# A change to a kernel

A Trainium2 kernel in Tile. Each change is traced through the code before it is run; then its result is given, and at the end why.

## The inputs

From the reference program:

~~~python
D_MODEL = 1024
BATCH = 1
SEQ = 256
DEPTH = 2
CHUNK = 64
N_A_LAYERS = DEPTH // 2
N_B_LAYERS = DEPTH - N_A_LAYERS
N_DENSE_FFN = (DEPTH + 1) // 2
N_MOE_FFN = DEPTH // 2
DEEPNORM_ALPHA = (2.0 * DEPTH) ** 0.25
DEEPNORM_BETA = (8.0 * DEPTH) ** -0.25
LN_EPS = 1e-5
RET_HEADS = 4
RET_QK_DIM = D_MODEL // RET_HEADS
RET_V_WIDTH = 2 * D_MODEL
RET_V_DIM = RET_V_WIDTH // RET_HEADS
RET_IN_WIDTH = 2 * D_MODEL + 2 * RET_V_WIDTH
ROPE_BASE = 10000.0
SB_HEADS = 16
SB_HEAD_DIM = D_MODEL // SB_HEADS
SB_QBLOCK = 128
D_FF = 2816
N_EXPERTS = 8
TOP_K = 2
D_EXPERT = 3584
kernel_name = "retention_stickbreaking_yoco_moe_deepnorm"
_drawn_inputs = setup_inputs
def setup_inputs(seed: int = 0) -> dict:
    key = jax.random.key(seed)
    ks = jax.random.split(key, 20)
    f32 = jnp.float32
    beta = DEEPNORM_BETA
    def nrm(k, shape, fan_in, gain=1.0):
        return jax.random.normal(k, shape, f32) * (fan_in ** -0.5) * gain
    x = jax.random.normal(ks[0], (BATCH, SEQ, D_MODEL), f32)
    ret_w_in = jnp.concatenate([
        nrm(ks[1], (N_A_LAYERS, D_MODEL, 2 * D_MODEL), D_MODEL),
        nrm(ks[2], (N_A_LAYERS, D_MODEL, RET_V_WIDTH), D_MODEL, beta),
        nrm(ks[3], (N_A_LAYERS, D_MODEL, RET_V_WIDTH), D_MODEL),
    ], axis=-1)
    ret_w_out = nrm(ks[4], (N_A_LAYERS, RET_V_WIDTH, D_MODEL), RET_V_WIDTH, beta)
    sb_w_kv = jnp.concatenate([
        nrm(ks[5], (D_MODEL, D_MODEL), D_MODEL),
        nrm(ks[6], (D_MODEL, D_MODEL), D_MODEL, beta),
    ], axis=-1)
    sb_w_q = nrm(ks[7], (N_B_LAYERS, D_MODEL, D_MODEL), D_MODEL)
    sb_w_out = nrm(ks[8], (N_B_LAYERS, D_MODEL, D_MODEL), D_MODEL, beta)
    ln_mix_g = 1.0 + 0.02 * jax.random.normal(ks[9], (DEPTH, D_MODEL), f32)
    ln_mix_b = 0.02 * jax.random.normal(ks[10], (DEPTH, D_MODEL), f32)
    ln_ffn_g = 1.0 + 0.02 * jax.random.normal(ks[11], (DEPTH, D_MODEL), f32)
    ln_ffn_b = 0.02 * jax.random.normal(ks[12], (DEPTH, D_MODEL), f32)
    ffn_w_in = nrm(ks[13], (N_DENSE_FFN, D_MODEL, 2 * D_FF), D_MODEL, beta)
    ffn_w_out = nrm(ks[14], (N_DENSE_FFN, D_FF, D_MODEL), D_FF, beta)
    moe_w_router = nrm(ks[15], (N_MOE_FFN, D_MODEL, N_EXPERTS), D_MODEL)
    moe_w_in = nrm(ks[16], (N_MOE_FFN, N_EXPERTS, D_MODEL, 2 * D_EXPERT), D_MODEL, beta)
    moe_w_out = nrm(ks[17], (N_MOE_FFN, N_EXPERTS, D_EXPERT, D_MODEL), D_EXPERT, beta)
    return {"x": x, "ret_w_in": ret_w_in, "ret_w_out": ret_w_out, "sb_w_kv": sb_w_kv,
            "sb_w_q": sb_w_q, "sb_w_out": sb_w_out, "ln_mix_g": ln_mix_g, "ln_mix_b": ln_mix_b,
            "ln_ffn_g": ln_ffn_g, "ln_ffn_b": ln_ffn_b, "ffn_w_in": ffn_w_in, "ffn_w_out": ffn_w_out,
            "moe_w_router": moe_w_router, "moe_w_in": moe_w_in, "moe_w_out": moe_w_out}
def setup_inputs(seed=0):
    import zlib
    import numpy as np
    out = dict(_drawn_inputs(seed))
    spreads = {}
    factors = {}
    for name, (base, spread) in spreads.items():
        noise = np.random.default_rng([zlib.crc32(name.encode()), seed]).standard_normal(out[name].shape)
        drawn = base * np.exp(spread * noise) if base else spread * noise
        out[name] = __import__('jax').numpy.asarray(drawn.astype(out[name].dtype))
    for name, factor in factors.items():
        out[name] = (out[name] * factor).astype(out[name].dtype)
    return out
~~~

## The kernel

This version passes the check below.

~~~python
import math
from contextlib import ExitStack
import numpy as np
import concourse.bass as bass
import concourse.tile as tile
from concourse import mybir
from concourse.bass import ds
from concourse._compat import with_exitstack
F32 = mybir.dt.float32
FR = mybir.dt.float32r
BF = mybir.dt.bfloat16
I32 = mybir.dt.int32
AF = mybir.ActivationFunctionType
OP = mybir.AluOpType
AX = mybir.AxisListType
PSUM = bass.MemoryType.PSUM
P = 128
S = 256
D = 1024
KD = D // P
ALPHA = 4.0 ** 0.25
EPS = 1e-5
RH = 4
DFF = 2816
NE = 8
DE = 3584
NF = DE // 512
SBH = 16
NEG = -1e30
C_ID = 0
C_U = 128
C_ONE = 256
C_NU = 384
C_NO = 512
C_MASK = 640
C_IOTA = 768
C_LT = 896
C_W = 960
R_COS = 0
R_SIN = 256
R_DEC = 512
R_W = 512 + RH * 384
def _constants():
    p = np.arange(128)
    ca = np.zeros((128, C_W), np.float32)
    ca[:, C_ID:C_ID + 128] = np.eye(128)
    ca[:, C_U:C_U + 128] = p[:, None] <= p[None, :]
    ca[:, C_ONE:C_ONE + 128] = 1.0
    ca[:, C_NU:C_NU + 128] = -1.0 * (p[:, None] >= p[None, :])
    ca[:, C_NO:C_NO + 128] = -1.0
    ca[:, C_MASK:C_MASK + 128] = np.where(p[:, None] >= p[None, :], NEG, 0.0)
    ca[:, C_IOTA:C_IOTA + 128] = p[None, :] + 1
    e = np.arange(8)
    ca[:, C_LT:C_LT + 64] = (e[None, :] < e[:, None]).reshape(1, 64)
    cr = np.zeros((128, R_W), np.float32)
    f = np.float32
    inv = (f(1.0) / (f(10000.0) ** (np.arange(0, 256, 2, dtype=f) / f(256)))).astype(f)
    ang = (np.arange(S, dtype=f)[None, :] * inv[:, None]).astype(f)
    cr[:, R_COS:R_COS + 256] = np.cos(ang)
    cr[:, R_SIN:R_SIN + 256] = np.sin(ang)
    n = np.arange(S)
    for h in range(RH):
        lg = math.log(1.0 - 2.0 ** (-5.0 - h))
        dec = np.exp(lg * np.abs(n[:, None] - n[None, :])) / 16.0
        dec = np.where((n[:, None] // 64) <= (n[None, :] // 64), dec, 0.0)
        o = R_DEC + h * 384
        cr[:, o:o + 256] = dec[:128]
        cr[:, o + 256:o + 384] = dec[128:, 128:]
    return ca, cr
def bcast_rows(row):
    return bass.AP(tensor=row.tensor, offset=row.offset, ap=[[0, P], [1, D]])
@with_exitstack
def trunk_kernel(ctx, tc, x, ret_w_in, ret_w_out, sb_w_kv, sb_w_q, sb_w_out, ln_mix_g, ln_mix_b,
                 ln_ffn_g, ln_ffn_b, ffn_w_in, ffn_w_out, moe_w_router, moe_w_in, moe_w_out,
                 const_a, const_r, out):
    nc = tc.nc
    consts = ctx.enter_context(tc.tile_pool(name="consts", bufs=1))
    raws = ctx.enter_context(tc.tile_pool(name="raws", bufs=3))
    hls = ctx.enter_context(tc.tile_pool(name="hls", bufs=3))
    res = ctx.enter_context(tc.tile_pool(name="res", bufs=1))
    small = ctx.enter_context(tc.tile_pool(name="small", bufs=4))
    psa = ctx.enter_context(tc.tile_pool(name="psa", bufs=2, space=PSUM))
    psw = ctx.enter_context(tc.tile_pool(name="psw", bufs=4, space=PSUM))
    cnt = [0]
    def nm(s):
        cnt[0] += 1
        return f"{s}{cnt[0]}"
    raw_pools = [raws, raws, raws]
    raw_i = [0]
    def raw_tile():
        pool = raw_pools[raw_i[0] % len(raw_pools)]
        raw_i[0] += 1
        return pool.tile([P, 4096], F32, tag="raw", name=nm("raw"))
    def load_cols(parts):
        r = raw_tile()
        w = sum(n for _, _, n in parts)
        v = r[:, :KD * w].rearrange("p (k f) -> p k f", k=KD)
        o = 0
        for ap, c0, n in parts:
            nc.sync.dma_start(v[:, :, o:o + n], ap[:, c0:c0 + n].rearrange("(k p) f -> p k f", p=P))
            o += n
        return v
    def load_rows(ap, r0, n):
        r = raw_tile()
        v = r[:, :n * 8].rearrange("p (k f) -> p k f", f=D)
        nc.sync.dma_start(v, ap[r0:r0 + n, :].rearrange("(k p) f -> p k f", p=P))
        return v
    def split(v):
        a, b = v.shape[1], v.shape[2]
        h = hls.tile([P, 2048], FR, tag="wh", name=nm("wh"))
        lo = hls.tile([P, 2048], FR, tag="wl", name=nm("wl"))
        hv = h[:, :a * b].rearrange("p (a b) -> p a b", a=a)
        lv = lo[:, :a * b].rearrange("p (a b) -> p a b", a=a)
        nc.scalar.copy(hv, v)
        nc.vector.tensor_sub(lv, v, hv.bitcast(F32))
        return hv, lv
    def wtile(name="pw"):
        return psw.tile([P, 512], F32, tag="pw", name=nm(name))
    def split_psum(p, h, lo):
        nc.scalar.copy(h, p)
        nc.vector.tensor_sub(lo, p, h.bitcast(F32))
    def mm3(o, sh, sl, mh, ml, first, last):
        nc.tensor.matmul(o, sl, mh, start=first, stop=False)
        nc.tensor.matmul(o, sh, mh, start=False, stop=False)
        nc.tensor.matmul(o, sh, ml, start=False, stop=last)
    ca = consts.tile([P, C_W], F32, name="ca")
    nc.scalar.dma_start(ca, const_a)
    ident = ca[:, C_ID:C_ID + 128]
    xctx = ExitStack()
    xtp = xctx.enter_context(tc.tile_pool(name="xtp", bufs=1))
    xT_h = xtp.tile([P, KD, S], FR, name="xT_h")
    xT_l = xtp.tile([P, KD, S], FR, name="xT_l")
    def transpose_x(src, t, dh, dl):
        for j in range(KD // 4):
            p = wtile("pt")
            pv = p.rearrange("p (k n) -> p k n", k=4)
            for k in range(4):
                kk = j * 4 + k
                nc.tensor.transpose(pv[:, k, :], src[:, kk * P:(kk + 1) * P], ident)
            split_psum(pv, dh[:, j * 4:j * 4 + 4, t * P:(t + 1) * P],
                       dl[:, j * 4:j * 4 + 4, t * P:(t + 1) * P])
    def new_x(name):
        return [res.tile([P, D], F32, tag=f"x{t}", name=f"{name}{t}", bufs=1) for t in range(2)]
    xs = new_x("x")
    for t in range(2):
        nc.sync.dma_start(xs[t], x[0, t * P:(t + 1) * P, :])
    def load_gb(g_row, b_row):
        g = res.tile([P, D], F32, tag="ln_g", name=nm("lng"))
        b = res.tile([P, D], F32, tag="ln_b", name=nm("lnb"))
        nc.gpsimd.dma_start(g, bcast_rows(g_row))
        nc.gpsimd.dma_start(b, bcast_rows(b_row))
        return g, b
    neghalf = consts.tile([P, 1], F32, name="neghalf")
    nc.gpsimd.memset(neghalf, -0.5)
    def rstd_of(stats, n, w):
        mv = small.tile([P, 2], F32, tag="mv", name=nm("mv"))
        nc.vector.bn_aggr(mv, stats)
        rs = small.tile([P, 1], F32, tag="rs", name=nm("rs"))
        nc.gpsimd.tensor_scalar(rs, mv[:, 1:2], EPS, None, OP.add)
        nc.gpsimd.tensor_tensor(rs, rs, neghalf, OP.pow)
        return mv, rs
    def ln_tile(xt, halves, gb):
        st = small.tile([P, 2, 6], F32, tag="st", name=nm("st"))
        for n in range(2):
            xv = xt[:, n * 512:(n + 1) * 512]
            if halves is not None:
                nc.vector.scalar_tensor_tensor(xv, xv, ALPHA, halves[n], OP.mult, OP.add)
            nc.vector.bn_stats(st[:, n, :], xv)
        mv, rs = rstd_of(st, 2, D)
        for n in range(2):
            sl = slice(n * 512, (n + 1) * 512)
            nc.vector.scalar_tensor_tensor(xt[:, sl], xt[:, sl], mv[:, 0:1], gb[0][:, sl], OP.subtract, OP.mult)
            nc.vector.scalar_tensor_tensor(xt[:, sl], xt[:, sl], rs, gb[1][:, sl], OP.mult, OP.add)
    def gemm_tok(v, dst, halves_rows=2, tiles=(0, 1)):
        hl = [split(v[:, i * 4:(i + 1) * 4, :]) for i in range(2)]
        for t in tiles:
            for k in range(KD):
                h, lo = hl[k // 4]
                mm3(dst[t], xT_h[:, k, t * P:(t + 1) * P], xT_l[:, k, t * P:(t + 1) * P],
                    h[:, k % 4, :], lo[:, k % 4, :], k == 0, k == KD - 1)
    def gemm_feat(v, dst):
        for i in range(2):
            h, lo = split(v[:, :, i * 256:(i + 1) * 256])
            for b in range(2):
                o = dst[i][:, b, :]
                for k in range(KD):
                    sl = slice(b * P, (b + 1) * P)
                    nc.tensor.matmul(o, lo[:, k, sl], xT_h[:, k, :], start=(k == 0), stop=False)
                    nc.tensor.matmul(o, h[:, k, sl], xT_h[:, k, :], start=False, stop=False)
                    nc.tensor.matmul(o, h[:, k, sl], xT_l[:, k, :], start=False, stop=(k == KD - 1))
    def gemm_out(v, a_h, a_l, accs, first, last, tile_major=False):
        kk = v.shape[1]
        hl = [split(v[:, i * 2:i * 2 + 2, :]) for i in range(kk // 2)]
        steps = [(t, k) for t in range(2) for k in range(kk)] if tile_major else \
                [(t, k) for i in range(kk // 2) for t in range(2) for k in (2 * i, 2 * i + 1)]
        for t, k in steps:
            h, lo = hl[k // 2]
            for n in range(2):
                sl = slice(n * 512, (n + 1) * 512)
                mm3(accs[t][:, n, :], a_h[:, k, t * P:(t + 1) * P], a_l[:, k, t * P:(t + 1) * P],
                    h[:, k % 2, sl], lo[:, k % 2, sl], first and k == 0, last and k == kk - 1)
    def new_acc(name):
        return [psa.tile([P, 2, 512], F32, tag="acc", name=nm(name)) for _ in range(2)]
    def split_T(src, dh, dl, t):
        p = wtile("pT")
        pv = p.rearrange("p (k n) -> p k n", k=4)
        nk = src.shape[1] // P
        for k in range(nk):
            nc.tensor.transpose(pv[:, k, :], src[:, k * P:(k + 1) * P], ident)
        split_psum(pv[:, :nk, :], dh[:, :nk, t * P:(t + 1) * P], dl[:, :nk, t * P:(t + 1) * P])
    w_in, w_o = ret_w_in[0], ret_w_out[0]
    with tc.tile_pool(name="ret", bufs=1) as rp, tc.tile_pool(name="ret2", bufs=2) as rp2:
        cr = rp.tile([P, R_W], F32, name="cr")
        nc.scalar.dma_start(cr, const_r)
        for t in range(2):
            transpose_x(xs[t], t, xT_h, xT_l)
        cos = cr[:, R_COS:R_COS + 256].rearrange("p (o n) -> p o n", o=1).to_broadcast((P, 2, S))
        sin = cr[:, R_SIN:R_SIN + 256].rearrange("p (o n) -> p o n", o=1).to_broadcast((P, 2, S))
        qk, vv, gg, oo = {}, {}, {}, {}
        def do_qk(h):
            v = load_cols([(w_in, h * 256, 256), (w_in, D + h * 256, 256)])
            dst = [wtile("pq").rearrange("p (b n) -> p b n", b=2) for _ in range(2)]
            gemm_feat(v, dst)
            r = []
            for i in range(2):
                a = rp.tile([P, 2, S], F32, tag="ra", name=nm("ra"))
                b = rp.tile([P, 2, S], F32, tag="rb", name=nm("rb"))
                nc.vector.tensor_mul(a, dst[i], cos)
                nc.vector.tensor_mul(b, dst[i], sin)
                o = rp.tile([P, 2, S], F32, tag=f"rot{i}", name=nm("rot"))
                nc.gpsimd.tensor_sub(o[:, 0, :], a[:, 0, :], b[:, 1, :])
                nc.gpsimd.tensor_add(o[:, 1, :], a[:, 1, :], b[:, 0, :])
                r.append(o)
            st = rp.tile([P, 384], F32, tag="st", name=nm("st"))
            ps = wtile("ps")
            for m in range(2):
                o = ps[:, 0:256] if m == 0 else ps[:, 256:384]
                for i in range(2):
                    nc.tensor.matmul(o, r[1][:, i, m * P:(m + 1) * P], r[0][:, i, m * P:S],
                                     start=(i == 0), stop=(i == 1))
            nc.vector.tensor_mul(st, ps[:, :384], cr[:, R_DEC + h * 384:R_DEC + (h + 1) * 384])
            qk[h] = st
        def do_v(h):
            v = load_cols([(w_in, 2 * D + h * 512, 512)])
            dst = [wtile("pv") for _ in range(2)]
            gemm_tok(v, dst)
            vs = rp.tile([P, 2, 512], F32, tag="v", name=nm("v"))
            for t in range(2):
                nc.scalar.copy(vs[:, t, :], dst[t])
            vv[h] = vs
        def do_g(h):
            v = load_cols([(w_in, 4 * D + h * 512, 512)])
            dst = [wtile("pg") for _ in range(2)]
            gemm_tok(v, dst)
            gs = rp.tile([P, 2, 512], F32, tag="g", name=nm("g"))
            for t in range(2):
                nc.scalar.activation(gs[:, t, :], dst[t], AF.Silu)
            gg[h] = gs
        def do_o(h):
            st, vs, gs = qk[h], vv[h], gg[h]
            oh = rp2.tile([P, 4, S], FR, tag="oh", name=nm("oh"))
            ol = rp2.tile([P, 4, S], FR, tag="ol", name=nm("ol"))
            for t in range(2):
                po = wtile("po")
                if t == 0:
                    nc.tensor.matmul(po, st[:, 0:128], vs[:, 0, :], start=True, stop=True)
                else:
                    nc.tensor.matmul(po, st[:, 128:256], vs[:, 0, :], start=True, stop=False)
                    nc.tensor.matmul(po, st[:, 256:384], vs[:, 1, :], start=False, stop=True)
                bs = small.tile([P, 1, 6], F32, tag="bs", name=nm("bs"))
                nc.vector.bn_stats(bs[:, 0, :], po)
                mv, rs = rstd_of(bs, 1, 512)
                nc.vector.scalar_tensor_tensor(gs[:, t, :], po, mv[:, 0:1], gs[:, t, :], OP.subtract, OP.mult)
                nc.scalar.activation(gs[:, t, :], gs[:, t, :], AF.Copy, scale=rs)
                split_T(gs[:, t, :], oh, ol, t)
            oo[h] = (oh, ol)
        accs = None
        def do_w(h):
            v = load_rows(w_o, h * 512, 512)
            gemm_out(v, oo[h][0], oo[h][1], accs, h == 0, h == RH - 1, tile_major=(h == RH - 1))
        gb = load_gb(ln_mix_g[0], ln_mix_b[0])
        accs = new_acc("racc")
        for h in range(RH):
            do_qk(h)
            do_v(h)
            if h > 0:
                do_w(h - 1)
            do_g(h)
            do_o(h)
        do_w(RH - 1)
        for t in range(2):
            ln_tile(xs[t], [accs[t][:, n, :] for n in range(2)], gb)
            transpose_x(xs[t], t, xT_h, xT_l)
    fw_in, fw_out = ffn_w_in[0], ffn_w_out[0]
    with tc.tile_pool(name="ffn", bufs=2) as fp:
        gb = load_gb(ln_ffn_g[0], ln_ffn_b[0])
        accs = new_acc("facc")
        pend = None
        NJ = 6
        for j in range(NJ):
            n = 512 if j < 5 else 256
            hs = fp.tile([P, 2, 512], F32, tag="hs", name=nm("hs"))
            if j < 5:
                pg = [wtile("pg") for _ in range(2)]
                pu = [wtile("pu") for _ in range(2)]
                gemm_tok(load_cols([(fw_in, j * 512, 512)]), pg)
                gemm_tok(load_cols([(fw_in, DFF + j * 512, 512)]), pu)
                gv, uv = pg, pu
            else:
                pgu = [wtile("pgu") for _ in range(2)]
                gemm_tok(load_cols([(fw_in, j * 512, 256), (fw_in, DFF + j * 512, 256)]), pgu)
                gv = [q[:, 0:256] for q in pgu]
                uv = [q[:, 256:512] for q in pgu]
            for t in range(2):
                nc.scalar.activation(hs[:, t, :n], gv[t][:, :n], AF.Silu)
                nc.vector.tensor_mul(hs[:, t, :n], hs[:, t, :n], uv[t][:, :n])
            if pend is not None:
                gemm_out(load_rows(fw_out, pend[2], 512), pend[0], pend[1], accs, pend[2] == 0, False)
            hh = fp.tile([P, 4, S], FR, tag="hh", name=nm("hh"))
            hl = fp.tile([P, 4, S], FR, tag="hl", name=nm("hl"))
            for t in range(2):
                split_T(hs[:, t, :n], hh, hl, t)
            pend = (hh, hl, j * 512)
        gemm_out(load_rows(fw_out, pend[2], 256), pend[0], pend[1], accs, False, True, tile_major=True)
        for t in range(2):
            ln_tile(xs[t], [accs[t][:, n, :] for n in range(2)], gb)
            transpose_x(xs[t], t, xT_h, xT_l)
    with tc.tile_pool(name="sb", bufs=1) as sp, tc.tile_pool(name="sb2", bufs=2) as sp2:
        gb = load_gb(ln_mix_g[1], ln_mix_b[1])
        neg_u = sp.tile([P, P], FR, name="neg_u")
        neg_o = sp.tile([P, P], FR, name="neg_o")
        idb = sp.tile([P, P], BF, name="idb")
        mkb = sp.tile([P, P], BF, name="mkb")
        nc.vector.tensor_copy(neg_u, ca[:, C_NU:C_NU + 128])
        nc.vector.tensor_copy(neg_o, ca[:, C_NO:C_NO + 128])
        nc.vector.tensor_copy(idb, ident)
        nc.vector.tensor_copy(mkb, ca[:, C_MASK:C_MASK + 128])
        vs = sp.tile([P, 2, D], F32, name="sbv")
        qT, kT, oT = {}, {}, {}
        def do_sv(c):
            dst = [wtile("pv") for _ in range(2)]
            gemm_tok(load_cols([(sb_w_kv, D + c * 512, 512)]), dst)
            for t in range(2):
                nc.scalar.copy(vs[:, t, c * 512:(c + 1) * 512], dst[t])
        def do_feat(w, c, tag, scale, store):
            dst = [wtile("pf").rearrange("p (b n) -> p b n", b=2) for _ in range(2)]
            gemm_feat(load_cols([(w, c * 512, 512)]), dst)
            o = sp.tile([P, 4, S], F32, tag=f"{tag}{c}", name=nm(tag))
            for i in range(2):
                nc.scalar.activation(o[:, 2 * i:2 * i + 2, :], dst[i], AF.Copy, scale=scale)
            store[c] = o
        def attention(pair):
            c, b = divmod(pair, 4)
            if b == 0:
                oT[c] = (sp.tile([P, 4, S], FR, tag=f"sbh{c}", name=nm("sbh")),
                         sp.tile([P, 4, S], FR, tag=f"sbl{c}", name=nm("sbl")))
            q, k = qT[c], kT[c]
            z = psa.tile([P, 2, 512], F32, tag="acc", name=nm("z"))
            for i in range(2):
                pr = slice(i * 64, (i + 1) * 64)
                nc.tensor.matmul(z[:, i, 0:256], k[pr, b, 0:128], q[pr, b, 0:256], start=True, stop=False)
                nc.tensor.matmul(z[:, i, 256:384], k[pr, b, 128:256], q[pr, b, 128:256], start=False, stop=False)
                nc.tensor.matmul(z[:, i, 0:128], idb, mkb, start=False, stop=False)
                nc.tensor.matmul(z[:, i, 256:384], idb, mkb, start=False, stop=True)
            zv = z[:, :, 0:384]
            a = sp2.tile([P, 2, 384], F32, tag="sa", name=nm("sa"))
            nc.scalar.activation(a, zv, AF.Abs)
            nc.scalar.activation(a, a, AF.Exp, scale=-1.0)
            nc.scalar.activation(a, a, AF.Ln, bias=1.0)
            nk = sp2.tile([P, 2, 384], F32, tag="sn", name=nm("sn"))
            nc.vector.scalar_tensor_tensor(nk, zv, 0.0, a, OP.max, OP.add)
            nh = sp2.tile([P, 2, 384], FR, tag="snh", name=nm("snh"))
            nl = sp2.tile([P, 2, 384], FR, tag="snl", name=nm("snl"))
            nc.vector.tensor_copy(nh, nk)
            nc.vector.tensor_sub(nl, nk, nh.bitcast(F32))
            for i in range(2):
                for part in (nh, nl):
                    last = part is nl
                    nc.tensor.matmul(z[:, i, 0:256], neg_u, part[:, i, 0:256], start=False, stop=False,
                                     skip_group_check=True)
                    nc.tensor.matmul(z[:, i, 256:384], neg_u, part[:, i, 256:384], start=False, stop=False,
                                     skip_group_check=True)
                    nc.tensor.matmul(z[:, i, 128:256], neg_o, part[:, i, 256:384], start=False, stop=last,
                                     skip_group_check=True)
            nc.scalar.activation(a, zv, AF.Exp)
            po = wtile("pso")
            for i in range(2):
                hd = pair * 2 + i
                pr = slice(i * 64, (i + 1) * 64)
                nc.tensor.matmul(po[pr, 0:256], vs[:, 0, hd * 64:(hd + 1) * 64], a[:, i, 0:256],
                                 start=True, stop=False)
                nc.tensor.matmul(po[pr, 128:256], vs[:, 1, hd * 64:(hd + 1) * 64], a[:, i, 256:384],
                                 start=False, stop=True)
            split_psum(po[:, 0:256], oT[c][0][:, b, :], oT[c][1][:, b, :])
        do_sv(0)
        do_sv(1)
        do_feat(sb_w_kv, 0, "kT", 1.0, kT)
        do_feat(sb_w_q[0], 0, "qT", 0.125, qT)
        attention(0)
        do_feat(sb_w_kv, 1, "kT", 1.0, kT)
        attention(1)
        attention(2)
        do_feat(sb_w_q[0], 1, "qT", 0.125, qT)
        for pair in range(3, 8):
            attention(pair)
        accs = new_acc("sacc")
        for c in range(2):
            gemm_out(load_rows(sb_w_out[0], c * 512, 512), oT[c][0], oT[c][1], accs, c == 0, c == 1,
                     tile_major=(c == 1))
        for t in range(2):
            ln_tile(xs[t], [accs[t][:, n, :] for n in range(2)], gb)
    xctx.close()
    rw, mw_in, mw_out = moe_w_router[0], moe_w_in[0], moe_w_out[0]
    mp = ctx.enter_context(tc.tile_pool(name="moe", bufs=1))
    mp2 = ctx.enter_context(tc.tile_pool(name="moe2", bufs=2))
    gb = load_gb(ln_ffn_g[1], ln_ffn_b[1])
    p1 = mp.tile([P, 2, NE], F32, name="p1")
    gates = mp.tile([P, 2, NE], F32, name="gates")
    nmax = mp.tile([P, 1], I32, name="nmax")
    xk_h = [mp.tile([P, D], FR, name=f"xk_h{t}") for t in range(2)]
    xk_l = [mp.tile([P, D], FR, name=f"xk_l{t}") for t in range(2)]
    with tc.tile_pool(name="router", bufs=1) as rt:
        wr = rt.tile([P, KD, NE], F32, name="wr")
        nc.gpsimd.dma_start(wr, rw.rearrange("(k p) e -> p k e", p=P))
        ub = rt.tile([P, P], BF, name="ub")
        ob = rt.tile([P, P], BF, name="ob")
        nc.gpsimd.tensor_copy(ub, ca[:, C_U:C_U + 128])
        nc.gpsimd.tensor_copy(ob, ca[:, C_ONE:C_ONE + 128])
        lg = rt.tile([P, 2, NE], F32, name="lg")
        for t in range(2):
            xf = rt.tile([P, KD, P], F32, tag="xf", name=nm("xf"))
            for j in range(2):
                p = wtile("pt")
                pv = p.rearrange("p (k n) -> p k n", k=4)
                for k in range(4):
                    kk = j * 4 + k
                    nc.tensor.transpose(pv[:, k, :], xs[t][:, kk * P:(kk + 1) * P], ident)
                nc.any.tensor_copy(xf[:, j * 4:j * 4 + 4, :], pv)
            pl = wtile("pl")
            for k in range(KD):
                nc.tensor.matmul(pl[:, :NE], xf[:, k, :], wr[:, k, :], start=(k == 0), stop=(k == KD - 1))
            nc.vector.tensor_copy(lg[:, t, :], pl[:, :NE])
            nc.scalar.copy(xk_h[t], xs[t])
            nc.gpsimd.tensor_sub(xk_l[t], xs[t], xk_h[t].bitcast(F32))
            nc.gpsimd.tensor_scalar(xs[t], xs[t], ALPHA, None, OP.mult)
        c1 = rt.tile([P, 2, NE, NE], F32, name="c1")
        c2 = rt.tile([P, 2, NE, NE], F32, name="c2")
        rank = rt.tile([P, 2, NE], F32, name="rank")
        mask = rt.tile([P, 2, NE], F32, name="mask")
        lt = ca[:, C_LT:C_LT + 64].rearrange("p (a b) -> p a b", a=NE)
        for t in range(2):
            le = lg[:, t, :].rearrange("p (e o) -> p e o", o=1).to_broadcast((P, NE, NE))
            lo = lg[:, t, :].rearrange("p (o e) -> p o e", o=1).to_broadcast((P, NE, NE))
            nc.vector.tensor_tensor(c1[:, t], lo, le, OP.is_gt)
            nc.vector.tensor_tensor(c2[:, t], lo, le, OP.is_equal)
            nc.vector.tensor_mul(c2[:, t], c2[:, t], lt)
        nc.vector.tensor_add(c1, c1, c2)
        nc.vector.tensor_reduce(rank, c1, axis=AX.X, op=OP.add)
        nc.vector.tensor_scalar(mask, rank, 1.5, None, OP.is_lt)
        mb = rt.tile([P, 2, NE], BF, name="mb")
        nc.vector.tensor_copy(mb, mask)
        pp = wtile("pp")
        nc.tensor.matmul(pp[:, 0:8], ub, mb[:, 0, :], start=True, stop=True)
        nc.tensor.matmul(pp[:, 8:16], ob, mb[:, 0, :], start=True, stop=False)
        nc.tensor.matmul(pp[:, 8:16], ub, mb[:, 1, :], start=False, stop=True)
        nc.vector.tensor_mul(p1.rearrange("p t e -> p (t e)"), pp[:, :16], mask.rearrange("p t e -> p (t e)"))
        pc = wtile("pc")
        nc.tensor.matmul(pc[:, 0:8], ob, mb[:, 0, :], start=True, stop=False)
        nc.tensor.matmul(pc[:, 0:8], ob, mb[:, 1, :], start=False, stop=True)
        nm_f = rt.tile([P, 1], F32, name="nm_f")
        nc.vector.tensor_reduce(nm_f, pc[:, :8], axis=AX.X, op=OP.max)
        nc.vector.tensor_copy(nmax, nm_f)
        mx = rt.tile([P, 2], F32, name="mx")
        ex = rt.tile([P, 2, NE], F32, name="ex")
        nc.vector.tensor_reduce(mx, lg, axis=AX.X, op=OP.max)
        nc.vector.tensor_tensor(ex, lg, mx.rearrange("p (t o) -> p t o", o=1).to_broadcast((P, 2, NE)), OP.subtract)
        nc.scalar.activation(ex, ex, AF.Exp)
        nc.vector.tensor_mul(ex, ex, mask)
        nc.vector.tensor_reduce(mx, ex, axis=AX.X, op=OP.add)
        nc.vector.reciprocal(mx, mx)
        nc.vector.tensor_tensor(gates, ex, mx.rearrange("p (t o) -> p t o", o=1).to_broadcast((P, 2, NE)), OP.mult)
    xraw = ctx.enter_context(tc.tile_pool(name="xraw", bufs=2))
    raw_pools[:] = [raws, raws, raws, xraw, xraw]
    raw_i[0] = 0
    iota1 = ca[:, C_IOTA:C_IOTA + 128]
    def one_hot(dst, col0, col1):
        for t, col in enumerate((col0, col1)):
            nc.vector.tensor_scalar(dst[:, t, :], iota1, col, None, OP.is_equal)
    def gather(e, pos):
        g = mp2.tile([P, 2, P], FR, tag="g", name=nm("g"))
        one_hot(g, pos[:, 0, e:e + 1], pos[:, 1, e:e + 1])
        xh = mp2.tile([P, KD, P], FR, tag="xgh", name=nm("xgh"))
        xl = mp2.tile([P, KD, P], FR, tag="xgl", name=nm("xgl"))
        for j in range(2):
            p = wtile("pgx")
            pv = p.rearrange("p (k n) -> p k n", k=4)
            for k in range(4):
                sl = slice((j * 4 + k) * P, (j * 4 + k + 1) * P)
                for t in range(2):
                    nc.tensor.matmul(pv[:, k, :], xk_h[t][:, sl], g[:, t, :], start=(t == 0), stop=False)
                    nc.tensor.matmul(pv[:, k, :], xk_l[t][:, sl], g[:, t, :], start=False, stop=(t == 1))
            split_psum(pv, xh[:, j * 4:j * 4 + 4, :], xl[:, j * 4:j * 4 + 4, :])
        gT = mp2.tile([P, S], FR, tag="gT", name=nm("gT"))
        p = wtile("pgt")
        for t in range(2):
            nc.tensor.transpose(p[:, t * P:(t + 1) * P], g[:, t, :].bitcast(F32), ident)
        nc.scalar.copy(gT, p[:, :S])
        gs = mp2.tile([P, 1], F32, tag="gs", name=nm("gs"))
        p = wtile("pgs")
        for t in range(2):
            nc.tensor.matmul(p[:, 0:1], g[:, t, :].bitcast(F32), gates[:, t, e:e + 1], start=(t == 0), stop=(t == 1))
        nc.vector.tensor_copy(gs, p[:, 0:1])
        return xh, xl, gT, gs
    def gemm_e(v, xh, xl, o):
        for i in range(2):
            h, lo = split(v[:, i * 4:(i + 1) * 4, :])
            for kk in range(4):
                k = i * 4 + kk
                mm3(o, xh[:, k, :], xl[:, k, :], h[:, kk, :], lo[:, kk, :], k == 0, k == KD - 1)
    def down(e, j, hh, hl, po):
        v = load_rows(mw_out[e], j * 512, 512)
        for i in range(2):
            h, lo = split(v[:, i * 2:i * 2 + 2, :])
            for kk in range(2):
                k = i * 2 + kk
                for n in range(2):
                    sl = slice(n * 512, (n + 1) * 512)
                    mm3(po[:, n, :], hh[:, k, :], hl[:, k, :], h[:, kk, sl], lo[:, kk, sl],
                        j == 0 and k == 0, j == NF - 1 and k == 3)
    def scatter(po, gT, gs):
        yh = mp2.tile([P, D], FR, tag="yh", name=nm("yh"), bufs=1)
        yl = mp2.tile([P, D], FR, tag="yl", name=nm("yl"), bufs=1)
        pf = po.rearrange("p a b -> p (a b)")
        nc.scalar.activation(yh, pf, AF.Copy, scale=gs)
        nc.vector.scalar_tensor_tensor(yl, pf, gs, yh.bitcast(F32), OP.mult, OP.subtract)
        for t in range(2):
            for n in range(2):
                sl = slice(n * 512, (n + 1) * 512)
                p = wtile("psc")
                nc.tensor.matmul(p, gT[:, t * P:(t + 1) * P], yl[:, sl], start=True, stop=False)
                nc.tensor.matmul(p, gT[:, t * P:(t + 1) * P], yh[:, sl], start=False, stop=True)
                nc.vector.tensor_add(xs[t][:, sl], xs[t][:, sl], p)
    def experts(pos):
        pend = None
        done = None
        nxt = gather(0, pos)
        for e in range(NE):
            xh, xl, gT, gs = nxt
            po = psa.tile([P, 2, 512], F32, tag="acc", name=nm("po"))
            for j in range(NF):
                pg = wtile("pg")
                gemm_e(load_cols([(mw_in[e], j * 512, 512)]), xh, xl, pg)
                hs = mp2.tile([P, 512], F32, tag="hs", name=nm("hs"))
                nc.scalar.activation(hs, pg, AF.Silu)
                pu = wtile("pu")
                gemm_e(load_cols([(mw_in[e], DE + j * 512, 512)]), xh, xl, pu)
                nc.vector.tensor_mul(hs, hs, pu)
                if done is not None and j == 1:
                    scatter(*done)
                    done = None
                if j == NF - 2 and e + 1 < NE:
                    nxt = gather(e + 1, pos)
                if pend is not None:
                    down(*pend[:5])
                    if pend[1] == NF - 1:
                        done = pend[4:7]
                hh = mp2.tile([P, 4, P], FR, tag="hh", name=nm("hh"))
                hl = mp2.tile([P, 4, P], FR, tag="hl", name=nm("hl"))
                split_T(hs, hh, hl, 0)
                pend = (e, j, hh, hl, po, gT, gs)
        down(*pend[:5])
        scatter(*pend[4:7])
    experts(p1)
    p2 = mp.tile([P, 2, NE], F32, name="p2")
    nc.vector.tensor_scalar(p2, p1, float(P), None, OP.subtract)
    most = nc.values_load(nmax[0:1, 0:1], min_val=0, max_val=S)
    with tc.If(most > P):
        experts(p2)
    for t in range(2):
        ln_tile(xs[t], None, gb)
        nc.sync.dma_start(out[0, t * P:(t + 1) * P, :], xs[t])
_INS = ["x", "ret_w_in", "ret_w_out", "sb_w_kv", "sb_w_q", "sb_w_out", "ln_mix_g", "ln_mix_b", "ln_ffn_g",
        "ln_ffn_b", "ffn_w_in", "ffn_w_out", "moe_w_router", "moe_w_in", "moe_w_out"]
_OUTS = [((1, 256, 1024), "float32")]
def kernel(**inputs):
    import concourse.bacc as _bacc
    from concourse.bass_utils import run_bass_kernel_spmd as _run
    nc = _bacc.Bacc("TRN2", target_bir_lowering=False, num_devices=1)
    given = {n: np.ascontiguousarray(inputs[n]) for n in _INS}
    given["const_a"], given["const_r"] = _constants()
    arrays, args = {}, []
    for name, a in given.items():
        arrays[f"in_{name}_dram"] = a
        args.append(nc.dram_tensor(f"in_{name}_dram", a.shape, mybir.dt.from_np(a.dtype), kind="ExternalInput").ap())
    for i, (shape, dtype) in enumerate(_OUTS):
        args.append(nc.dram_tensor(f"out_{i}_dram", shape, mybir.dt.from_np(np.dtype(dtype)),
                                   kind="ExternalOutput").ap())
    with tile.TileContext(nc) as tc:
        trunk_kernel(tc, *args)
    r = _run(nc, [arrays], core_ids=[0])
    return r.results[0]["out_0_dram"]
~~~

## The check

Each version is built for the chip and then run in the instruction-level simulator with its race detector on. The run must end, and the outputs must be finite and agree with the reference within bounds. A version can fail by a data race, a semaphore race, a deadlock, NaN or inf, wrong values, a read of memory that it has not written, or a refusal by the build. The simulator fills memory that was never written with NaN and refuses most reads of bytes that still belong to an earlier tile. Tile gives a tile its slot at its first write; tiles of one tag take their slots in the order in which the code first writes them, while other ready work may be reordered; a deadlock over slots is found when the kernel is built. The race detector takes semaphore waits and drains, with what follows from them, as order. Queue order serves between TensorE's matmuls and transposes, except in the row-tile case below; on another engine it does not order a compute instruction's write after an earlier compute instruction's read, whatever the distance. It also counts as data races, when nothing orders them, two engines on one PSUM bank and 32-partition quadrant, reads included; two matmuls from different row tiles of one tiling mode into one bank and quadrant; and two Pool instructions in which different Q7 cores both read or both write the same 16 partitions, the cores being counted from each operand's start partition. A wait on an engine's compute instruction covers its earlier compute instructions. Most reads of SBUF or PSUM bytes last written under another tensor's name are refused, padding included.

## Change 1, to the kernel above

~~~diff
--- before.py
+++ after.py
@@ -171,36 +171,52 @@
             sl = slice(n * 512, (n + 1) * 512)
             nc.vector.scalar_tensor_tensor(xt[:, sl], xt[:, sl], mv[:, 0:1], gb[0][:, sl], OP.subtract, OP.mult)
             nc.vector.scalar_tensor_tensor(xt[:, sl], xt[:, sl], rs, gb[1][:, sl], OP.mult, OP.add)
-    def gemm_tok(v, dst, halves_rows=2, tiles=(0, 1)):
+    def gemm_tok(v, dst, mid=None):
         hl = [split(v[:, i * 4:(i + 1) * 4, :]) for i in range(2)]
-        for t in tiles:
+        for t in range(2):
             for k in range(KD):
                 h, lo = hl[k // 4]
                 mm3(dst[t], xT_h[:, k, t * P:(t + 1) * P], xT_l[:, k, t * P:(t + 1) * P],
                     h[:, k % 4, :], lo[:, k % 4, :], k == 0, k == KD - 1)
-    def gemm_feat(v, dst):
-        for i in range(2):
-            h, lo = split(v[:, :, i * 256:(i + 1) * 256])
-            for b in range(2):
-                o = dst[i][:, b, :]
-                for k in range(KD):
-                    sl = slice(b * P, (b + 1) * P)
-                    nc.tensor.matmul(o, lo[:, k, sl], xT_h[:, k, :], start=(k == 0), stop=False)
-                    nc.tensor.matmul(o, h[:, k, sl], xT_h[:, k, :], start=False, stop=False)
-                    nc.tensor.matmul(o, h[:, k, sl], xT_l[:, k, :], start=False, stop=(k == KD - 1))
-    def gemm_out(v, a_h, a_l, accs, first, last, tile_major=False):
-        kk = v.shape[1]
-        hl = [split(v[:, i * 2:i * 2 + 2, :]) for i in range(kk // 2)]
-        steps = [(t, k) for t in range(2) for k in range(kk)] if tile_major else \
-                [(t, k) for i in range(kk // 2) for t in range(2) for k in (2 * i, 2 * i + 1)]
-        for t, k in steps:
-            h, lo = hl[k // 2]
-            for n in range(2):
-                sl = slice(n * 512, (n + 1) * 512)
-                mm3(accs[t][:, n, :], a_h[:, k, t * P:(t + 1) * P], a_l[:, k, t * P:(t + 1) * P],
-                    h[:, k % 2, sl], lo[:, k % 2, sl], first and k == 0, last and k == kk - 1)
+            if t == 0 and mid is not None:
+                mid()
+    def gemm_feat_half(v, i, dst, mid=None):
+        h, lo = split(v[:, :, i * 256:(i + 1) * 256])
+        for b in range(2):
+            o = dst[:, b, :]
+            sl = slice(b * P, (b + 1) * P)
+            for k in range(KD):
+                nc.tensor.matmul(o, lo[:, k, sl], xT_h[:, k, :], start=(k == 0), stop=False)
+                nc.tensor.matmul(o, h[:, k, sl], xT_h[:, k, :], start=False, stop=False)
+                nc.tensor.matmul(o, h[:, k, sl], xT_l[:, k, :], start=False, stop=(k == KD - 1))
+            if b == 0 and mid is not None:
+                mid()
+    def split_rows(v):
+        return [split(v[:, i * 2:i * 2 + 2, :]) for i in range(v.shape[1] // 2)]
+    def out_part(hl, k0, a, acc, t, first, last, n_major=True):
+        ks = [(i, kk) for i in range(len(hl)) for kk in range(2)]
+        steps = [(n, k) for n in range(2) for k in ks] if n_major else [(n, k) for k in ks for n in range(2)]
+        for n, (i, kk) in steps:
+            h, lo = hl[i]
+            k = k0 + 2 * i + kk
+            mm3(acc[n], a[0][:, k, t * P:(t + 1) * P], a[1][:, k, t * P:(t + 1) * P],
+                h[:, kk, n * 512:(n + 1) * 512], lo[:, kk, n * 512:(n + 1) * 512],
+                first and (i, kk) == ks[0], last and (i, kk) == ks[-1])
+    def gemm_out(v, a, accs, first, last, mid=None):
+        hl = split_rows(v)
+        nh = len(hl)
+        if last:
+            for t in range(2):
+                out_part(hl, 0, a, accs[t], t, first, last)
+        else:
+            for i in range(nh):
+                for t in range(2):
+                    out_part(hl[i:i + 1], 2 * i, a, accs[t], t, first and i == 0, False, n_major=False)
+                if i == 0 and mid is not None:
+                    mid()
     def new_acc(name):
-        return [psa.tile([P, 2, 512], F32, tag="acc", name=nm(name)) for _ in range(2)]
+        tiles = [psa.tile([P, 2, 512], F32, tag="acc", name=nm(name)) for _ in range(2)]
+        return [[t[:, n, :] for n in range(2)] for t in tiles]
     def split_T(src, dh, dl, t):
         p = wtile("pT")
         pv = p.rearrange("p (k n) -> p k n", k=4)
@@ -208,6 +224,13 @@
         for k in range(nk):
             nc.tensor.transpose(pv[:, k, :], src[:, k * P:(k + 1) * P], ident)
         split_psum(pv[:, :nk, :], dh[:, :nk, t * P:(t + 1) * P], dl[:, :nk, t * P:(t + 1) * P])
+    def norm_a(accs, gb, trans=True):
+        for t in range(2):
+            ln_tile(xs[t], accs[t], gb)
+            if trans and t == 0:
+                transpose_x(xs[t], t, xT_h, xT_l)
+    def norm_b():
+        transpose_x(xs[1], 1, xT_h, xT_l)
     w_in, w_o = ret_w_in[0], ret_w_out[0]
     with tc.tile_pool(name="ret", bufs=1) as rp, tc.tile_pool(name="ret2", bufs=2) as rp2:
         cr = rp.tile([P, R_W], F32, name="cr")
@@ -219,18 +242,21 @@
         qk, vv, gg, oo = {}, {}, {}, {}
         def do_qk(h):
             v = load_cols([(w_in, h * 256, 256), (w_in, D + h * 256, 256)])
-            dst = [wtile("pq").rearrange("p (b n) -> p b n", b=2) for _ in range(2)]
-            gemm_feat(v, dst)
             r = []
             for i in range(2):
+                dst = wtile("pq").rearrange("p (b n) -> p b n", b=2)
+                gemm_feat_half(v, i, dst)
                 a = rp.tile([P, 2, S], F32, tag="ra", name=nm("ra"))
                 b = rp.tile([P, 2, S], F32, tag="rb", name=nm("rb"))
-                nc.vector.tensor_mul(a, dst[i], cos)
-                nc.vector.tensor_mul(b, dst[i], sin)
+                nc.vector.tensor_mul(a, dst, cos)
+                nc.vector.tensor_mul(b, dst, sin)
                 o = rp.tile([P, 2, S], F32, tag=f"rot{i}", name=nm("rot"))
                 nc.gpsimd.tensor_sub(o[:, 0, :], a[:, 0, :], b[:, 1, :])
                 nc.gpsimd.tensor_add(o[:, 1, :], a[:, 1, :], b[:, 0, :])
                 r.append(o)
+            qk[h] = r
+        def do_s(h):
+            r = qk[h]
             st = rp.tile([P, 384], F32, tag="st", name=nm("st"))
             ps = wtile("ps")
             for m in range(2):
@@ -258,8 +284,6 @@
             gg[h] = gs
         def do_o(h):
             st, vs, gs = qk[h], vv[h], gg[h]
-            oh = rp2.tile([P, 4, S], FR, tag="oh", name=nm("oh"))
-            ol = rp2.tile([P, 4, S], FR, tag="ol", name=nm("ol"))
             for t in range(2):
                 po = wtile("po")
                 if t == 0:
@@ -272,59 +296,75 @@
                 mv, rs = rstd_of(bs, 1, 512)
                 nc.vector.scalar_tensor_tensor(gs[:, t, :], po, mv[:, 0:1], gs[:, t, :], OP.subtract, OP.mult)
                 nc.scalar.activation(gs[:, t, :], gs[:, t, :], AF.Copy, scale=rs)
+        def do_t(h):
+            gs = gg[h]
+            oh = rp2.tile([P, 4, S], FR, tag="oh", name=nm("oh"))
+            ol = rp2.tile([P, 4, S], FR, tag="ol", name=nm("ol"))
+            for t in range(2):
                 split_T(gs[:, t, :], oh, ol, t)
             oo[h] = (oh, ol)
         accs = None
-        def do_w(h):
+        def do_w(h, mid=None):
             v = load_rows(w_o, h * 512, 512)
-            gemm_out(v, oo[h][0], oo[h][1], accs, h == 0, h == RH - 1, tile_major=(h == RH - 1))
+            gemm_out(v, oo[h], accs, h == 0, h == RH - 1, mid=mid)
         gb = load_gb(ln_mix_g[0], ln_mix_b[0])
         accs = new_acc("racc")
+        do_qk(0)
         for h in range(RH):
-            do_qk(h)
             do_v(h)
             if h > 0:
+                do_t(h - 1)
+            do_s(h)
+            if 0 < h < RH - 1:
                 do_w(h - 1)
             do_g(h)
+            if h < RH - 1:
+                do_qk(h + 1)
             do_o(h)
+        do_w(RH - 2, mid=lambda: do_t(RH - 1))
         do_w(RH - 1)
-        for t in range(2):
-            ln_tile(xs[t], [accs[t][:, n, :] for n in range(2)], gb)
-            transpose_x(xs[t], t, xT_h, xT_l)
+        norm_a(accs, gb)
     fw_in, fw_out = ffn_w_in[0], ffn_w_out[0]
     with tc.tile_pool(name="ffn", bufs=2) as fp:
         gb = load_gb(ln_ffn_g[0], ln_ffn_b[0])
         accs = new_acc("facc")
         pend = None
+        def trans(hs, n):
+            hh = fp.tile([P, 4, S], FR, tag="hh", name=nm("hh"))
+            hl = fp.tile([P, 4, S], FR, tag="hl", name=nm("hl"))
+            for t in range(2):
+                split_T(hs[:, t, :n], hh, hl, t)
+            return hh, hl
         NJ = 6
         for j in range(NJ):
             n = 512 if j < 5 else 256
             hs = fp.tile([P, 2, 512], F32, tag="hs", name=nm("hs"))
+            mid = norm_b if j == 0 else None
             if j < 5:
-                pg = [wtile("pg") for _ in range(2)]
-                pu = [wtile("pu") for _ in range(2)]
-                gemm_tok(load_cols([(fw_in, j * 512, 512)]), pg)
-                gemm_tok(load_cols([(fw_in, DFF + j * 512, 512)]), pu)
-                gv, uv = pg, pu
+                gv = [wtile("pg") for _ in range(2)]
+                uv = [wtile("pu") for _ in range(2)]
+                gemm_tok(load_cols([(fw_in, j * 512, 512)]), gv, mid)
+                for t in range(2):
+                    nc.scalar.activation(hs[:, t, :], gv[t], AF.Silu)
+                if pend is not None:
+                    pend = (*trans(pend[0], 512), pend[1])
+                gemm_tok(load_cols([(fw_in, DFF + j * 512, 512)]), uv)
+                for t in range(2):
+                    nc.vector.tensor_mul(hs[:, t, :], hs[:, t, :], uv[t])
             else:
                 pgu = [wtile("pgu") for _ in range(2)]
+                pend = (*trans(pend[0], 512), pend[1])
                 gemm_tok(load_cols([(fw_in, j * 512, 256), (fw_in, DFF + j * 512, 256)]), pgu)
-                gv = [q[:, 0:256] for q in pgu]
-                uv = [q[:, 256:512] for q in pgu]
-            for t in range(2):
-                nc.scalar.activation(hs[:, t, :n], gv[t][:, :n], AF.Silu)
-                nc.vector.tensor_mul(hs[:, t, :n], hs[:, t, :n], uv[t][:, :n])
+                for t in range(2):
+                    nc.scalar.activation(hs[:, t, :256], pgu[t][:, 0:256], AF.Silu)
+                    nc.vector.tensor_mul(hs[:, t, :256], hs[:, t, :256], pgu[t][:, 256:512])
             if pend is not None:
-                gemm_out(load_rows(fw_out, pend[2], 512), pend[0], pend[1], accs, pend[2] == 0, False)
-            hh = fp.tile([P, 4, S], FR, tag="hh", name=nm("hh"))
-            hl = fp.tile([P, 4, S], FR, tag="hl", name=nm("hl"))
-            for t in range(2):
-                split_T(hs[:, t, :n], hh, hl, t)
-            pend = (hh, hl, j * 512)
-        gemm_out(load_rows(fw_out, pend[2], 256), pend[0], pend[1], accs, False, True, tile_major=True)
-        for t in range(2):
-            ln_tile(xs[t], [accs[t][:, n, :] for n in range(2)], gb)
-            transpose_x(xs[t], t, xT_h, xT_l)
+                tl = []
+                gemm_out(load_rows(fw_out, pend[2], 512), pend[:2], accs, pend[2] == 0, False,
+                         mid=(lambda: tl.append(trans(hs, 256))) if j == 5 else None)
+            pend = (hs, j * 512)
+        gemm_out(load_rows(fw_out, 5 * 512, 256), tl[0], accs, False, True)
+        norm_a(accs, gb)
     with tc.tile_pool(name="sb", bufs=1) as sp, tc.tile_pool(name="sb2", bufs=2) as sp2:
         gb = load_gb(ln_mix_g[1], ln_mix_b[1])
         neg_u = sp.tile([P, P], FR, name="neg_u")
@@ -342,18 +382,15 @@
             gemm_tok(load_cols([(sb_w_kv, D + c * 512, 512)]), dst)
             for t in range(2):
                 nc.scalar.copy(vs[:, t, c * 512:(c + 1) * 512], dst[t])
-        def do_feat(w, c, tag, scale, store):
-            dst = [wtile("pf").rearrange("p (b n) -> p b n", b=2) for _ in range(2)]
-            gemm_feat(load_cols([(w, c * 512, 512)]), dst)
-            o = sp.tile([P, 4, S], F32, tag=f"{tag}{c}", name=nm(tag))
-            for i in range(2):
-                nc.scalar.activation(o[:, 2 * i:2 * i + 2, :], dst[i], AF.Copy, scale=scale)
-            store[c] = o
-        def attention(pair):
+        def do_feat_half(v, c, i, tag, scale, store, mid=None):
+            if i == 0:
+                store[c] = sp.tile([P, 4, S], F32, tag=f"{tag}{c}", name=nm(tag))
+            dst = wtile("pf").rearrange("p (b n) -> p b n", b=2)
+            gemm_feat_half(v, i, dst, mid)
+            nc.scalar.activation(store[c][:, 2 * i:2 * i + 2, :], dst, AF.Copy, scale=scale)
+        zt, at = {}, {}
+        def att_a(pair):
             c, b = divmod(pair, 4)
-            if b == 0:
-                oT[c] = (sp.tile([P, 4, S], FR, tag=f"sbh{c}", name=nm("sbh")),
-                         sp.tile([P, 4, S], FR, tag=f"sbl{c}", name=nm("sbl")))
             q, k = qT[c], kT[c]
             z = psa.tile([P, 2, 512], F32, tag="acc", name=nm("z"))
             for i in range(2):
@@ -373,6 +410,9 @@
             nl = sp2.tile([P, 2, 384], FR, tag="snl", name=nm("snl"))
             nc.vector.tensor_copy(nh, nk)
             nc.vector.tensor_sub(nl, nk, nh.bitcast(F32))
+            zt[pair] = (z, a, nh, nl)
+        def att_c(pair):
+            z, a, nh, nl = zt[pair]
             for i in range(2):
                 for part in (nh, nl):
                     last = part is nl
@@ -382,7 +422,13 @@
                                      skip_group_check=True)
                     nc.tensor.matmul(z[:, i, 128:256], neg_o, part[:, i, 256:384], start=False, stop=last,
                                      skip_group_check=True)
-            nc.scalar.activation(a, zv, AF.Exp)
+            nc.scalar.activation(a, z[:, :, 0:384], AF.Exp)
+        def att_e(pair):
+            c, b = divmod(pair, 4)
+            z, a, nh, nl = zt[pair]
+            if b == 0:
+                oT[c] = (sp.tile([P, 4, S], FR, tag=f"sbh{c}", name=nm("sbh")),
+                         sp.tile([P, 4, S], FR, tag=f"sbl{c}", name=nm("sbl")))
             po = wtile("pso")
             for i in range(2):
                 hd = pair * 2 + i
@@ -392,23 +438,51 @@
                 nc.tensor.matmul(po[pr, 128:256], vs[:, 1, hd * 64:(hd + 1) * 64], a[:, i, 256:384],
                                  start=False, stop=True)
             split_psum(po[:, 0:256], oT[c][0][:, b, :], oT[c][1][:, b, :])
-        do_sv(0)
-        do_sv(1)
-        do_feat(sb_w_kv, 0, "kT", 1.0, kT)
-        do_feat(sb_w_q[0], 0, "qT", 0.125, qT)
-        attention(0)
-        do_feat(sb_w_kv, 1, "kT", 1.0, kT)
-        attention(1)
-        attention(2)
-        do_feat(sb_w_q[0], 1, "qT", 0.125, qT)
-        for pair in range(3, 8):
-            attention(pair)
-        accs = new_acc("sacc")
-        for c in range(2):
-            gemm_out(load_rows(sb_w_out[0], c * 512, 512), oT[c][0], oT[c][1], accs, c == 0, c == 1,
-                     tile_major=(c == 1))
-        for t in range(2):
-            ln_tile(xs[t], [accs[t][:, n, :] for n in range(2)], gb)
+        def do_sv(c, mid=None):
+            dst = [wtile("pv") for _ in range(2)]
+            gemm_tok(load_cols([(sb_w_kv, D + c * 512, 512)]), dst, mid)
+            for t in range(2):
+                nc.scalar.copy(vs[:, t, c * 512:(c + 1) * 512], dst[t])
+        wq = sb_w_q[0]
+        do_sv(0, norm_b)
+        for w, tag, scale, store in ((sb_w_kv, "kT", 1.0, kT), (wq, "qT", 0.125, qT)):
+            v = load_cols([(w, 0, 512)])
+            for i in range(2):
+                do_feat_half(v, 0, i, tag, scale, store)
+        att_a(0)
+        pair = 0
+        for w, tag, scale, store in ((sb_w_kv, "kT", 1.0, kT), (wq, "qT", 0.125, qT)):
+            v = load_cols([(w, 512, 512)])
+            for i in range(2):
+                do_feat_half(v, 1, i, tag, scale, store)
+                att_c(pair)
+                if pair < 3:
+                    att_a(pair + 1)
+                att_e(pair)
+                pair += 1
+        att_a(4)
+        att_a(5)
+        do_sv(1, lambda: att_c(4))
+        att_e(4)
+        att_a(6)
+        att_c(5)
+        hl0 = split_rows(load_rows(sb_w_out[0], 0, 512))
+        acc0 = [wtile("sacc") for _ in range(2)]
+        out_part(hl0[0:1], 0, oT[0], acc0, 0, True, False)
+        att_e(5)
+        att_a(7)
+        att_c(6)
+        out_part(hl0[1:2], 2, oT[0], acc0, 0, False, False)
+        att_e(6)
+        att_c(7)
+        att_e(7)
+        acc1 = psa.tile([P, 2, 512], F32, tag="acc", name=nm("sacc"))
+        accs = [acc0, [acc1[:, n, :] for n in range(2)]]
+        out_part(hl0, 0, oT[0], accs[1], 1, True, False)
+        hl1 = split_rows(load_rows(sb_w_out[0], 512, 512))
+        for t in range(2):
+            out_part(hl1, 0, oT[1], accs[t], t, False, True)
+        norm_a(accs, gb, trans=False)
     xctx.close()
     rw, mw_in, mw_out = moe_w_router[0], moe_w_in[0], moe_w_out[0]
     mp = ctx.enter_context(tc.tile_pool(name="moe", bufs=1))
~~~

### Trace

1. Hunks in order.
- `gemm_tok` loses `tiles`, gains `mid` called after t=0.
- `gemm_feat_half` handles one 256-column half into one `pw` bank.
- `split_rows`, `out_part` and a new `gemm_out` replace the old one (tags `wh`/`wl`, 3 slots each).
- `new_acc` returns bank slices.
- `norm_a`/`norm_b` split the LayerNorm and transposes, so the t=1 transpose moves into the next phase.
- Retention: `do_qk` split into `do_qk`/`do_s`, `do_o` into `do_o`/`do_t`; the head loop is reordered (tags `rot0`, `rot1`, `st`, `v`, `g` with 1 slot, `oh`/`ol` with 2).
- FFN: `hs` is transposed one trip later, `tl` carries the last pair.
- Stick-breaking: `attention` becomes `att_a`/`att_c`/`att_e`, interleaved; `acc0` moves to two `pw` banks, `acc1` is one `psa` tile.

2. PSUM total. `psa` is 2 tiles of 2 banks and `psw` 4 tiles of 1 bank: 8 banks, the same as before. SBUF tags and shapes in `rp`, `rp2`, `fp`, `sp`, `sp2` are unchanged, so no space sum is needed.

3. `out_part` indices. For a non-last `gemm_out`, `hl[i:i+1]` with k0=2i gives local i=0 and k=2i+kk, so k runs 0,1 then 2,3. The start flag is `first and i == 0` combined with `(i, kk) == ks[0]`, so it is set once per n, on k=0. For a last call over 512 rows, k0=0 and two halves give k=0..3, with stop at `ks[-1]`. Each n has its own bank. The Trainium skill's PSUM page says a start clears the written-bits of its own bank and quadrants only, and no two open groups share a bank here.

4. Retention order. Expanded: qk0; v0 s0 g0 qk1 o0; v1 t0 s1 w0 g1 qk2 o1; v2 t1 s2 w1 g2 qk3 o2; v3 t2 s3 g3 o3; w2 with t3 in the middle; w3. Is any one-slot tile overwritten before its last reader? `rot` of head 1 (qk1) follows s0, its reader. `st` of head 1 (s1) follows o0. `v` of head 1 follows o0. `g` of head 1 (g1) follows t0, which reads `gs`. For head 3, g3 follows t2. All previous readers come earlier in the code, so each slot wait points backward.

5. `qk[h]` holds `r` after `do_qk` and `st` after `do_s` by the kept line `qk[h] = st`. `do_o(h)` runs after `do_s(h)` in every trip, so it never sees the list.

6. `oh`/`ol`, two slots. t3 writes the slot of head 1, whose reader w1 ran in trip 2; w2 still reads head 2 in the other slot. w3 reads `oo[3]`, set inside w2's `mid`. Each head is accumulated once: w0 at h=1, w1 at h=2, w2 and w3 after the loop. Start is on h=0, stop on h=3.

7. Does any reader of t=1 columns of xT run before `norm_b`? After retention the first reader is `gemm_tok(..., gv, mid)` at j=0: its t=0 pass reads columns 0:128, written by `norm_a`; then `mid()` transposes `xs[1]`; then t=1 reads. `uv` comes after. After the FFN, `do_sv(0, norm_b)` does the same, and the feature GEMMs that read all 256 columns follow it. `norm_a` runs `ln_tile` for both t, so `xs[1]` is normalised before `norm_b`. The overwrite of xT_h cols 0:128 follows all of the previous phase's readers.

8. `pw` slots at j=0: first writes are gv0, pt, pt, gv1, then uv0, uv1. The `uv` tiles are named early but take slots at first write. gv0 plus one pt plus gv1 never exceeds 4 live, and each pt leaves by `split_psum`. For j=1: gv0, gv1, pT, pT, uv0, uv1; gv is released by Silu, coded before `trans`.

9. FFN `pend`. j=0 leaves (hs0, 0). j=1 turns it into (hh, hl, 0), runs `gemm_out` with first true, then leaves (hs1, 512). j=3 uses rows 1024 the same way. j=5: hs4 is transposed, `gemm_out` uses rows 2048:2560, and `mid` transposes `hs[:, t, :256]` into `tl[0]`; the final call uses rows 2560:2816, with one split and k=0,1. `split_T` gives nk=2, which covers exactly the k read. The lambda runs within its trip, so `hs` is hs5. `hs` slots: hs2's Silu in trip 2 waits on hs0, read by `trans` in trip 1. `hh` slots: hh5 reuses hh3's, whose reader was trip 4.

10. At j=5, Silu on ScalarE reads `pgu[t][:, 0:256]` and VectorE reads 256:512 of the same bank, which would be a collision if unordered. The multiply also reads `hs[:, t, :256]` written by that Silu, so it waits for it; t=0 and t=1 are in different banks.

11. Attention inputs. In the loop `att_a(pair + 1)` reaches pair 3 at most, which uses kT[0], qT[0]. `att_a(4)` follows all four halves of c=1. `vs`: pairs 0..3 read columns 0:512, from `do_sv(0)`. Pairs 4..7 read 512:1024; `att_e(4)` follows `do_sv(1, ...)`. The second `do_sv` definition shadows the first before any call.

12. `z` slots, two. z2 needs z0 freed: its last reader is the Exp in `att_c(0)`, earlier. At the tail z4, z5 are live; `att_c(4)` runs in `do_sv(1)`'s middle before z6; `att_c(5)` precedes z7. `acc1` takes z6's slot after `att_c(6)`. `sa`: a6 follows `att_e(4)`, a7 follows `att_e(5)`, so both two-slot uses point backward. `snh`/`snl` are last read in `att_c`, also earlier.

13. Could delaying `att_c` lose the partial z? Its start=False matmuls add where the bit is set; in this kernel, whose transposes are all float32, only a start in the same bank would clear it. The intervening feature and V matmuls write `pw` banks, and the next `att_a` the other `psa` tile. Row-tiled score matmuls at partitions 0 and 64 keep separate banks (i=0, i=1).

14. `acc0` holds two `pw` banks from before `att_e(5)` to `ln_tile`. Remaining demand is one `pso` at a time in two slots: no cycle. The first part uses k=0,1 (start), the second `hl0[1:2]` with k0=2, then `hl1` over oT[1] with stop. `acc1` takes all four k of hl0 with start, then hl1. oT[0] is complete at `att_e(3)`, oT[1] at `att_e(7)`, before hl1 is used.

15. `wh`/`wl` there: hl0 holds 2 of 3; hl1[0] takes the third, hl1[1] waits for hl0[0], whose last reader (acc1's part) needs only z6's slot and oT[0]. That wait ends. The router's `pt` tiles come after `ln_tile` reads acc0.

16. Weighing: no step found a read before its write, an over-full tag or a lost group. The riskiest new access is `norm_b` filling xT columns 128:256 inside the next GEMM, closed by `if t == 0 and mid is not None: mid()` ahead of the t=1 pass. Second is `acc0` in `pw`, closed by the one-bank demand of `att_e`. The forecast is a pass.

Verdict before the run: it passes the check (chance of passing: 88 in 100).

### Result

The version passed the check.

## Why change 1 passed

A near version read memory that it had not written, or went out of bounds:

~~~text
RuntimeError: Attempt to read data for sbuf tensor sbv_2774 (id: 284) accessed memory that's potentially conflicting with
  - hs302_2332 (line 332, id: 236)
~~~

From that version to this one (the hunks that bear on the fault; 4 others are left out):

~~~diff
--- before.py
+++ after.py
@@ -455,15 +463,24 @@
         att_a(4)
         att_a(5)
-        do_sv(1, lambda: (att_c(4), att_a(6), att_e(4)))
+        do_sv(1, lambda: att_c(4))
+        att_e(4)
+        att_a(6)
         att_c(5)
+        hl0 = split_rows(load_rows(sb_w_out[0], 0, 512))
+        acc0 = [wtile("sacc") for _ in range(2)]
+        out_part(hl0[0:1], 0, oT[0], acc0, 0, True, False)
+        att_e(5)
         att_a(7)
-        att_e(5)
         att_c(6)
+        out_part(hl0[1:2], 2, oT[0], acc0, 0, False, False)
         att_e(6)
         att_c(7)
         att_e(7)
-        accs = new_acc("sacc")
-        for c in range(2):
-            gemm_out(load_rows(sb_w_out[0], c * 512, 512), oT[c][0], oT[c][1], accs, c == 0, c == 1)
+        acc1 = psa.tile([P, 2, 512], F32, tag="acc", name=nm("sacc"))
+        accs = [acc0, [acc1[:, n, :] for n in range(2)]]
+        out_part(hl0, 0, oT[0], accs[1], 1, True, False)
+        hl1 = split_rows(load_rows(sb_w_out[0], 512, 512))
+        for t in range(2):
+            out_part(hl1, 0, oT[1], accs[t], t, False, True)
         norm_a(accs, gb, trans=False)
     xctx.close()
~~~

The place most easily broken is the upper half of `vs`. `att_e(4)` covers heads 8 and 9, so its matmuls read `vs` columns 512 to 639. Those bytes are written only by `nc.scalar.copy(vs[:, t, c * 512:(c + 1) * 512], dst[t])` with c=1, which `do_sv` issues after `gemm_tok` returns. `mid` runs inside `gemm_tok`, before that copy. This version keeps `do_sv(1, lambda: att_c(4))` and puts `att_e(4)` on the next line; `att_c(4)` touches only `z`, `a`, `nh`, `nl` and the constants.

The near version passed `lambda: (att_c(4), att_a(6), att_e(4))`, so the matmuls came ahead of the copies in code order, and Tile has no earlier writer to wait on. Columns 512 to 1023 had then no write under that name, and by the message the bytes read among them conflict with an FFN `hs` tile. That matches "sbv_2774 ... potentially conflicting with hs302_2332". The message does not name the instruction; `att_e(4)` is the likely reader, being the only reader of columns from 512 up in that lambda. The deciding rule, that most reads of bytes last written under another tensor's name are refused, this one among them, comes from the check and the message.

On a chip. No chip run of this version is shown, and a pass in the simulator leaves that open.

The trace in hindsight. The forecast was right. Step 11 decided it: pairs 4 to 7 read columns 512 to 1023, and "`att_e(4)` follows `do_sv(1, ...)`". The closing step ranked `norm_b` and `acc0` as riskiest, while the near version broke on the `vs` order that step 11 had closed. The pass settles, for the simulator, the slot orders of steps 4, 6, 8, 12, 14 and 15 and the delayed accumulation of step 13. No step rested on left-out lines.

To carry over. When work is moved into a callback inside a producer, check whether the producer's final copy into the shared tile is issued before or after the callback, and compare the exact columns that the moved work reads with those already written.
